# A change to a kernel

A Trainium2 kernel in Tile. Each change is traced through the code before it is run; then its result is given, and at the end why.

## The inputs

From the reference program:

~~~python
D_MODEL = 1024
BATCH = 1
SEQ = 2048
DEPTH = 2
MEM_LEN = 256
MIX_W = D_MODEL
GROUP_W = MIX_W // 4
N_FOX_HEADS = 4
N_SB_HEADS = 4
N_MLA_HEADS = 4
N_MEM_HEADS = 4
HEAD_DIM = GROUP_W // 4
MLA_Q_RANK = 256
MLA_KV_RANK = 128
MLA_NOPE = HEAD_DIM
MLA_ROPE = 32
MLA_V = GROUP_W // N_MLA_HEADS
ROPE_THETA = 10000.0
BLOCK_Q = 128
LN_EPS = 1e-5
RMS_EPS = 1e-6
FOX_FORGET_BIAS_INIT = 3.0
DEEPNORM_ALPHA = (2 * DEPTH) ** 0.25
DEEPNORM_BETA = (8 * DEPTH) ** -0.25
SPLIT_SIZES = (GROUP_W, GROUP_W, GROUP_W, N_FOX_HEADS,
               GROUP_W, GROUP_W, GROUP_W,
               MLA_Q_RANK, MLA_KV_RANK, MLA_ROPE,
               GROUP_W,
               MIX_W)
IN_COLS = sum(SPLIT_SIZES)
kernel_name = 'hybrid_fox_stickbreak_mla_memory_deepnorm'
_drawn_inputs = setup_inputs
def setup_inputs(seed: int = 0) -> dict:
    key = jax.random.key(seed)
    ks = jax.random.split(key, 18)
    f32 = jnp.float32
    nrm = lambda k, shape: jax.random.normal(k, shape, f32)
    return {
        'x': nrm(ks[0], (BATCH, SEQ, D_MODEL)),
        'mem': nrm(ks[1], (BATCH, MEM_LEN, D_MODEL)),
        'ln_in_g': 1.0 + 0.02 * nrm(ks[2], (D_MODEL,)),
        'ln_in_b': 0.02 * nrm(ks[3], (D_MODEL,)),
        'mem_ln_g': 1.0 + 0.02 * nrm(ks[4], (D_MODEL,)),
        'mem_ln_b': 0.02 * nrm(ks[5], (D_MODEL,)),
        'w_in': nrm(ks[6], (DEPTH, D_MODEL, IN_COLS)) * D_MODEL ** -0.5,
        'b_forget': FOX_FORGET_BIAS_INIT + 0.1 * nrm(ks[7], (DEPTH, N_FOX_HEADS)),
        'mla_q_norm_g': 1.0 + 0.02 * nrm(ks[8], (DEPTH, MLA_Q_RANK)),
        'w_mla_q_up': nrm(ks[9], (DEPTH, MLA_Q_RANK, N_MLA_HEADS * (MLA_NOPE + MLA_ROPE))) * MLA_Q_RANK ** -0.5,
        'mla_kv_norm_g': 1.0 + 0.02 * nrm(ks[10], (DEPTH, MLA_KV_RANK)),
        'w_mla_kv_up': nrm(ks[11], (DEPTH, MLA_KV_RANK, N_MLA_HEADS * (MLA_NOPE + MLA_V))) * MLA_KV_RANK ** -0.5,
        'w_mem_kv': nrm(ks[12], (DEPTH, D_MODEL, 2 * GROUP_W)) * D_MODEL ** -0.5,
        'w_out': nrm(ks[13], (DEPTH, MIX_W, D_MODEL)) * (MIX_W ** -0.5 * DEEPNORM_BETA),
        'ln_g': 1.0 + 0.02 * nrm(ks[14], (DEPTH, D_MODEL)),
        'ln_b': 0.02 * nrm(ks[15], (DEPTH, D_MODEL)),
    }
def setup_inputs(seed=0):
    import zlib
    import numpy as np
    out = dict(_drawn_inputs(seed))
    spreads = {}
    factors = {'mem': 3.798,
     'ln_in_g': 2.77,
     'ln_in_b': 2.906,
     'mem_ln_g': 8.0,
     'mem_ln_b': 8.0,
     'b_forget': 64.0,
     'mla_q_norm_g': 8.0,
     'w_mla_q_up': 3.846,
     'mla_kv_norm_g': 8.0,
     'w_mla_kv_up': 3.198,
     'w_mem_kv': 3.494}
    for name, (base, spread) in spreads.items():
        noise = np.random.default_rng([zlib.crc32(name.encode()), seed]).standard_normal(out[name].shape)
        drawn = base * np.exp(spread * noise) if base else spread * noise
        out[name] = __import__('jax').numpy.asarray(drawn.astype(out[name].dtype))
    for name, factor in factors.items():
        out[name] = (out[name] * factor).astype(out[name].dtype)
    return out
~~~

## The kernel

This version passes the check below.

~~~python
import math
from contextlib import ExitStack
import concourse.bass as bass
import concourse.tile as tile
from concourse import bass_isa, mybir
from concourse.masks import make_identity
from concourse._compat import with_exitstack
F16 = mybir.dt.float16
BF16 = mybir.dt.bfloat16
F32 = mybir.dt.float32
I32 = mybir.dt.int32
AF = mybir.ActivationFunctionType
ALU = mybir.AluOpType
AX = mybir.AxisListType
D = 1024
S = 2048
DEPTH = 2
MEM = 256
P = 128
KC = D // P
NT = S // P
NCH = S // 512
LN_EPS = 1e-5
RMS_EPS = 1e-6
ALPHA = (2 * DEPTH) ** 0.25
HEAD_SCALE = 0.125
MLA_SCALE = 96.0 ** -0.5
EXPM = 0x7F800000
NEG = -1.0e38
C_Q = {"fox": 0, "sb": 772, "mem": 1956}
C_K = {"fox": 256, "sb": 1028}
C_V = {"fox": 512, "sb": 1284}
C_F, C_CQ, C_KR, C_G = 768, 1540, 1924, 2212
E20 = 2.0 ** -20
NSC = 240
TOP = 2.0 ** 15
LN_TOP = 15.0 * math.log(2.0)
PLAN = [["sb0"], ["sb1", "lat"], ["fox0"], ["fox1"], ["mla0", "mem0"], ["mla1", "mem1"]]
KCOF = {"fox": 0, "sb": 2, "mla": 4, "mem": 6}
@with_exitstack
def hybrid_kernel(ctx: ExitStack, tc: tile.TileContext, x, mem, ln_in_g, ln_in_b, mem_ln_g, mem_ln_b,
                  w_in, b_forget, mla_q_norm_g, w_mla_q_up, mla_kv_norm_g, w_mla_kv_up, w_mem_kv,
                  w_out, ln_g, ln_b, cos_t, sin_t, cs_d, out):
    nc = tc.nc
    x = x[0]
    mem = mem[0]
    out = out[0]
    def pool(name, bufs, space=None):
        if space is None:
            return ctx.enter_context(tc.tile_pool(name=name, bufs=bufs))
        return ctx.enter_context(tc.tile_pool(name=name, bufs=bufs, space=space))
    cp = pool("cp", 1)
    hp = pool("hp", NCH)
    kp = pool("kp", 5)
    vp = pool("vp", 5)
    qp = pool("qp", 2)
    stp = pool("stp", 2)
    rawp = pool("rawp", 5)
    wp = pool("wp", 6)
    ptp = pool("ptp", 2)
    sbp = pool("sbp", 9)
    phl = pool("phl", 3)
    gp = pool("gp", 2)
    op = pool("op", 1)
    smp = pool("smp", 12)
    sm2 = pool("sm2", 2)
    scp = pool("scp", 1)
    ps_s = pool("ps_s", 2, bass.MemoryType.PSUM)
    ps_o = pool("ps_o", 2, bass.MemoryType.PSUM)
    ps_p = pool("ps_p", 1, bass.MemoryType.PSUM)
    ps_g = pool("ps_g", 1, bass.MemoryType.PSUM)
    dr = pool("dr", 1, bass.MemoryType.DRAM)
    V, A, G, T = nc.vector, nc.scalar, nc.gpsimd, nc.tensor
    dma = nc.sync.dma_start
    dmaT = nc.sync.dma_start_transpose
    uid = [0]
    def nm(s):
        uid[0] += 1
        return f"{s}_{uid[0]}"
    id_bf = cp.tile([P, P], BF16, name="id_bf")
    make_identity(nc, id_bf)
    id_f = cp.tile([P, P], F32, name="id_f")
    make_identity(nc, id_f)
    masks = {}
    for kind, base in (("c", 0), ("s", -1)):
        m = cp.tile([P, P], BF16, name="mask_" + kind)
        G.memset(m, 0.0)
        G.affine_select(m, m, pattern=[[-1, P]], compare_op=ALU.is_ge, fill=NEG, base=base, channel_multiplier=1)
        masks[kind] = m
    sc_all = scp.tile([P, NSC], F32, name="sc_all")
    sc_at = [0]
    def sc_tile(n=1):
        sc_at[0] += n
        assert sc_at[0] <= NSC
        return sc_all[:, sc_at[0] - n:sc_at[0]]
    def pow2(bound, n=1):
        s, u = sc_tile(n), sc_tile(n)
        V.tensor_scalar(bound, bound, 2.0 ** -90, None, op0=ALU.max)
        V.tensor_scalar(s.bitcast(I32), bound.bitcast(I32), EXPM, EXPM, op0=ALU.bitwise_and, op1=ALU.bitwise_xor)
        V.tensor_scalar(u.bitcast(I32), bound.bitcast(I32), EXPM, None, op0=ALU.bitwise_and)
        V.tensor_scalar(s, s, 2.0 ** 13, None, op0=ALU.mult)
        V.tensor_scalar(u, u, 2.0 ** -14, None, op0=ALU.mult)
        return s, u
    def absmax(dst, src):
        V.tensor_reduce(dst, src, axis=AX.X, op=ALU.max, apply_absolute_value=True)
    def allmax(m, n):
        r = smp.tile([P, 8], F32, name=nm("am"), tag="am", bufs=4)
        G.partition_all_reduce(r[:, :n], m[:, :n], P, bass_isa.ReduceOp.max)
        return r
    def split(hi, lo, src, s, eng=0):
        A.activation(hi, src, AF.Copy, scale=s)
        V.scalar_tensor_tensor(lo, src, s, hi, op0=ALU.mult, op1=ALU.subtract)
    def raw_tile():
        return rawp.tile([P, 512], F32, name=nm("raw"), tag="raw")
    def wprep(srcs):
        raws, res = [], []
        m = smp.tile([P, 8], F32, name=nm("wm"), tag="wm", bufs=4)
        for j, src in enumerate(srcs):
            for a in range(2):
                r = raw_tile()
                dma(r.rearrange("p (k n) -> p k n", n=P), src[a * 512:(a + 1) * 512].rearrange("(k p) n -> p k n", p=P))
                absmax(m[:, 2 * j + a:2 * j + a + 1], r)
                raws.append(r)
        n = len(raws)
        V.tensor_reduce(m[:, 7:8], m[:, :n], axis=AX.X, op=ALU.max)
        b = allmax(m[:, 7:8], 1)
        s, u = pow2(b[:, 0:1])
        for j in range(len(srcs)):
            w = wp.tile([P, 2, KC, P], F16, name=nm("w"), tag="w")
            for a in range(2):
                split(w[:, 0, a * 4:a * 4 + 4], w[:, 1, a * 4:a * 4 + 4],
                      raws[2 * j + a].rearrange("p (k n) -> p k n", n=P), s)
            res.append(w)
        return res, s, u
    def bound_gb(g, b, f):
        m = smp.tile([P, 8], F32, name=nm("gb"), tag="gb", bufs=4)
        absmax(m[:, 0:1], g)
        if b is None:
            V.tensor_scalar(m[:, 2:3], m[:, 0:1], f, None, op0=ALU.mult)
        else:
            absmax(m[:, 1:2], b)
            V.tensor_scalar(m[:, 2:3], m[:, 0:1], m[:, 1:2], f, op0=ALU.add, op1=ALU.mult)
        return pow2(m[:, 2:3])
    def rsqrt(v, n):
        y = smp.tile([P, 8], F32, name=nm("ry"), tag="ry", bufs=4)[:, :n]
        t = smp.tile([P, 8], F32, name=nm("rt"), tag="rt", bufs=4)[:, :n]
        V.tensor_scalar(y.bitcast(I32), v.bitcast(I32), 1, None, op0=ALU.logical_shift_right)
        V.tensor_scalar(y.bitcast(I32), y.bitcast(I32), -1.0, float(0x5F3759DF), op0=ALU.mult, op1=ALU.add)
        for _ in range(4):
            V.scalar_tensor_tensor(t, y, 0.5, y, op0=ALU.mult, op1=ALU.mult)
            V.tensor_tensor(t, t, v, op=ALU.mult)
            V.scalar_tensor_tensor(y, t, 1.5, y, op0=ALU.subtract, op1=ALU.mult)
        V.tensor_copy(v, y)
    def granule(name, shape=(P, 1024), dt=F32):
        return sbp.tile(list(shape), dt, name=nm(name), tag="sb")
    def load_gb(g, b, scaled=True):
        t = [granule("gb"), granule("gb")]
        for a, row in zip(t, (g, b)):
            dma(a, row.partition_broadcast(P))
        if not scaled:
            return t, None, None
        s, u = bound_gb(t[0], t[1], 32.0)
        for a in t:
            V.tensor_scalar(a, a, s, None, op0=ALU.mult)
        return t, s, u
    def layer_norm(xs, gb):
        n = len(xs)
        mv = smp.tile([P, 2, 4], F32, name=nm("mv"), tag="mv", bufs=4)
        for t, xt in enumerate(xs):
            st = sm2.tile([P, 2, 6], F32, name=nm("bst"), tag="bst")
            xv = xt.rearrange("p (a f) -> p a f", a=2)
            for a in range(2):
                V.bn_stats(st[:, a], xv[:, a])
            V.bn_aggr(mv[:, :, t], st)
        V.tensor_scalar(mv[:, 1, :n], mv[:, 1, :n], LN_EPS, None, op0=ALU.add)
        rsqrt(mv[:, 1, :n], n)
        for t, xt in enumerate(xs):
            V.scalar_tensor_tensor(xt, xt, mv[:, 0, t:t + 1], gb[0], op0=ALU.subtract, op1=ALU.mult)
            V.scalar_tensor_tensor(xt, xt, mv[:, 1, t:t + 1], gb[1], op0=ALU.mult, op1=ALU.add)
    def to_T(xt, dst, pool_lo):
        hi, lo, both = hl_tile(D)
        A.copy(hi, xt)
        (G if pool_lo else V).tensor_tensor(lo, xt, hi, op=ALU.subtract)
        dmaT(dst, both)
    def mm3(ps, lw, rw, first=True, last=True):
        n = len(lw)
        for k in range(n):
            (lh, ll), (rh, rl) = lw[k], rw[k]
            T.matmul(ps, lh, rh, start=(first and k == 0), stop=False)
            T.matmul(ps, lh, rl, start=False, stop=False)
            T.matmul(ps, ll, rh, start=False, stop=(last and k == n - 1))
    def stack(ps, s, dst, n=512):
        for h in range(2):
            src = ps[h * 64:(h + 1) * 64, :n]
            sh = s if isinstance(s, float) else s[h * 64:(h + 1) * 64]
            A.activation(dst[0:64, h, :n], src, AF.Copy, scale=sh)
            V.scalar_tensor_tensor(dst[64:128, h, :n], src, sh, dst[0:64, h, :n], op0=ALU.mult, op1=ALU.subtract)
    def q_stack(ps, s, dst):
        stack(ps, s, dst[:, :, 0])
        dma(dst[0:64, :, 1], dst[64:128, :, 0])
        dma(dst[64:128, :, 1], dst[0:64, :, 0])
    def wops(w):
        return [(w[:, 0, k], w[:, 1, k]) for k in range(KC)]
    memTd = dr.tile([P, 2, KC, MEM], F16, name="memTd")
    def mem_prologue():
        gb, s, u = load_gb(mem_ln_g, mem_ln_b)
        mt2 = ptp.tile([P, 2, KC, MEM], F16, name=nm("memT"), tag="pt")
        mt = [mt2[:, 0], mt2[:, 1]]
        for t in range(2):
            xt = granule("mx")
            dma(xt, mem[t * P:(t + 1) * P])
            layer_norm([xt], gb)
            to_T(xt, mt2[:, :, :, t * P:(t + 1) * P], True)
        dma(memTd, mt2)
        return s, u
    def scores(kind, h, i, b, qs, ks, qr, kr):
        n = min(1024, (i + 1) * P - 1024 * b)
        ps = ps_s.tile([P, 1024], F32, name=nm("s"), tag="s")
        subs = [(c, min(512, n - 512 * (c - 2 * b))) for c in (2 * b, 2 * b + 1) if n > 512 * (c - 2 * b)]
        j = i % 4
        npass = 3 if kind == "mla" else 2
        for v in range(npass):
            for c, m in subs:
                o = (c - 2 * b) * 512
                last = v == npass - 1 and c != i // 4
                if v < 2:
                    T.matmul(ps[:, o:o + m], qs[:, h, v, j * P:(j + 1) * P], ks[c][:, h, :m],
                             start=(v == 0), stop=last)
                else:
                    T.matmul(ps[:, o:o + m], qr[:, h, j * P:(j + 1) * P], kr[:, c * 4:c * 4 + m // P, :],
                             start=False, stop=last)
        if b == i // 8:
            o = (i - 8 * b) * P
            T.matmul(ps[:, o:o + P], id_bf, masks["s" if kind == "sb" else "c"], start=False, stop=True)
        return ps, n
    def pcol(pt, a, k, kb, j0):
        c1 = 16 + a * kb[1] + k
        if j0:
            return pt[:, c1, :]
        c0 = a * kb[0] + k
        return pt[:, c0:c1 + 1:c1 - c0, :]
    def hl_tile(n):
        t = phl.tile([P, 2048], F16, name=nm("hl"), tag="phl")
        return t[:, :n], t[:, n:2 * n], t[:, :2 * n]
    def emit_T(both, n, pt, j):
        dmaT(pt[:, 16 * j:16 * j + 2 * (n // P), :], both)
    def softmax_tile(kind, h, i, j, qs, ks, qr, kr, fb, sc, nsc, su):
        sm = smp.tile([P, 8], F32, name=nm("sm"), tag="sm", bufs=12)
        nb = i // 8 + 1
        n_all = (i + 1) * P
        at = []
        for b in range(nb):
            ps, n = scores(kind, h, i, b, qs, ks, qr, kr)
            t = granule("sb")[:, :n]
            if kind == "fox":
                V.tensor_tensor_reduce(t, ps[:, :n], fb[b][:, :n], 1.0, -3.0e38, ALU.add, ALU.max, sm[:, b:b + 1])
            else:
                V.tensor_scalar(t, ps[:, :n], 1.0, None, op0=ALU.mult, op1=ALU.max, accum_out=sm[:, b:b + 1])
            at.append(t)
        if nb == 2:
            V.tensor_tensor(sm[:, 0:1], sm[:, 0:1], sm[:, 1:2], op=ALU.max)
        V.tensor_scalar(sm[:, 2:3], sm[:, 0:1], nsc, LN_TOP, op0=ALU.mult, op1=ALU.add)
        col = h * 4 + i % 4
        for b, t in enumerate(at):
            A.activation(t, t, AF.Exp, scale=sc, bias=sm[:, 2:3], accum_out=su[:, b, col:col + 1])
        def half(b, pt):
            t = at[b]
            n = min(1024, n_all - 1024 * b)
            hi, lo, both = hl_tile(n)
            A.copy(hi, t)
            (G if j else V).tensor_tensor(lo, t, hi, op=ALU.subtract)
            emit_T(both, n, pt, j)
        return half
    def stick_tile(h, i, j, qs, ks, sc, nsc):
        carry = [None]
        def half(b, pt):
            ps, n = scores("sb", h, i, b, qs, ks, None, None)
            keep, w = granule("kp")[:, :n], granule("sg")[:, :n]
            A.activation(keep, ps[:, :n], AF.Sigmoid, scale=nsc)
            A.activation(w, ps[:, :n], AF.Sigmoid, scale=sc)
            cy = TOP if carry[0] is None else carry[0]
            V.tensor_tensor_scan(keep[:, ::-1], keep[:, ::-1], keep[:, ::-1], cy, op0=ALU.mult, op1=ALU.bypass)
            G.tensor_scalar(w[:, n - 1:n], w[:, n - 1:n], cy, 1.0, op0=ALU.mult, op1=ALU.mult)
            G.tensor_tensor(w[:, :n - 1], w[:, :n - 1], keep[:, 1:n], op=ALU.mult)
            if b:
                ct = smp.tile([P, 8], F32, name=nm("cy"), tag="cy", bufs=8)
                V.tensor_copy(ct[:, 0:1], keep[:, 0:1])
                carry[0] = ct[:, 0:1]
            hi, lo, both = hl_tile(n)
            A.copy(hi, w)
            V.tensor_tensor(lo, w, hi, op=ALU.subtract)
            emit_T(both, n, pt, j)
        return half
    def gate_sig(w, u, c, hops_c):
        ps = ps_g.tile([P, 512], F32, name=nm("pg"), tag="g")
        mm3(ps, wops(w), hops_c)
        sg = gp.tile([P, 512], F32, name=nm("sg"), tag="sg")
        A.activation(sg, ps, AF.Sigmoid, scale=u)
        V.scalar_tensor_tensor(sg, ps, 2.0 ** -50, sg, op0=ALU.mult, op1=ALU.mult)
        return sg
    def gate_tanh(w, u2, c, hops_c):
        ps = ps_g.tile([P, 512], F32, name=nm("pg"), tag="g")
        mm3(ps, wops(w), hops_c)
        sg = gp.tile([P, 512], F32, name=nm("sg"), tag="sg")
        A.activation(sg, ps, AF.Tanh, scale=u2)
        V.scalar_tensor_tensor(sg, sg, 1.0, ps, op0=ALU.add, op1=ALU.mult)
        return sg
    def norm_gate(sg, su, nb):
        if nb == 2:
            V.tensor_tensor(su[:, 0], su[:, 0], su[:, 1], op=ALU.add)
        V.reciprocal(su[:, 0], su[:, 0])
        rx = stp.tile([P, 4, 2, 64], F32, name=nm("rx"), tag="hilo")
        A.activation(rx, su[:, 0].rearrange("p (h t o) -> p t h o", h=2, o=1).broadcast_to([P, 4, 2, 64]),
                     AF.Copy, scale=2.0 ** -36)
        rb = ps_g.tile([P, 512], F32, name=nm("rb"), tag="g")
        for t in range(4):
            T.transpose(rb[:, t * P:(t + 1) * P], rx[:, t].rearrange("p h d -> p (h d)"), id_f)
        V.tensor_tensor(sg, sg, rb, op=ALU.mult)
    def half_sum(o, og, h):
        own, other = (o[h * 64:(h + 1) * 64], o[64 - h * 64:128 - h * 64])
        dst = og[h * 64:(h + 1) * 64]
        A.copy(dst, other)
        V.tensor_tensor(dst, own, dst, op=ALU.add)
    def emit_g(og, sg, dst):
        G.tensor_tensor(og, og, sg, op=ALU.mult)
        for u in range(2):
            src = og[:, u * 256:(u + 1) * 256]
            gh = op.tile([P, 2, 256], F16, name=nm("gh"), tag="gh")
            A.copy(gh[:, 0], src)
            G.tensor_tensor(gh[:, 1], src, gh[:, 0], op=ALU.subtract)
            dma(dst[:, :, u * 256:(u + 1) * 256], gh)
    def layer(l, hT, s_h, u_h, s_m, u_m, ah):
        gd = dr.tile([KC, P, 2, S], F16, name=f"gd{l}")
        fds = dr.tile([2, 2, S], F32, name=f"fds{l}")
        ctd = dr.tile([NCH, P, 3, 2, 512], F16, name=f"ctd{l}")
        krd = dr.tile([P, NT, P], F16, name=f"krd{l}")
        fd = dr.tile([4, S], F32, name=f"fd{l}")
        fld = dr.tile([4, S], F32, name=f"fld{l}")
        U_G = sc_tile(8)
        W = w_in[l]
        info = {}
        def hops(c, kcs=range(KC)):
            return [(hT[c][:, 0, k, :], hT[c][:, 1, k, :]) for k in kcs]
        def htile(c, t):
            return [(hT[c][:, 0, k, t * P:(t + 1) * P], hT[c][:, 1, k, t * P:(t + 1) * P]) for k in range(KC)]
        def S_of(s, u, s_x, u_x):
            S_, U_ = sc_tile(), sc_tile()
            V.tensor_scalar(S_, s, s_x, E20, op0=ALU.mult, op1=ALU.mult)
            V.tensor_scalar(U_, u, u_x, 2.0 ** 20, op0=ALU.mult, op1=ALU.mult)
            return S_, U_
        def latent():
            gqk = raw_tile()[:, :384]
            dma(gqk[:, 0:256], mla_q_norm_g[l].partition_broadcast(P))
            dma(gqk[:, 256:384], mla_kv_norm_g[l].partition_broadcast(P))
            s_cq, u_cq = bound_gb(gqk[:, 0:256], None, 16.0)
            s_ck, u_ck = bound_gb(gqk[:, 256:384], None, 16.0)
            V.tensor_scalar(gqk[:, 0:256], gqk[:, 0:256], s_cq, None, op0=ALU.mult)
            V.tensor_scalar(gqk[:, 256:384], gqk[:, 256:384], s_ck, None, op0=ALU.mult)
            (w1, w2), s1, u1 = wprep([W[:, C_CQ:C_CQ + P], W[:, C_CQ + P:C_CQ + 2 * P]])
            (w3,), s3, u3 = wprep([W[:, C_CQ + 2 * P:C_CQ + 3 * P]])
            rawt = raw_tile()[:, :288].rearrange("p (k n) -> p k n", n=36)
            dma(rawt[:, :, 0:32], W[:, C_KR:C_KR + 32].rearrange("(k p) n -> p k n", p=P))
            dma(rawt[:, :, 32:36], W[:, C_F:C_F + 4].rearrange("(k p) n -> p k n", p=P))
            m = smp.tile([P, 8], F32, name=nm("wm"), tag="wm", bufs=4)
            absmax(m[:, 0:1], rawt.rearrange("p k n -> p (k n)"))
            b = allmax(m, 1)
            s4, u4 = pow2(b[:, 0:1])
            w4 = kp.tile([P, 2, KC, 36], F16, name=nm("w4"), tag="k")
            split(w4[:, 0], w4[:, 1], rawt, s4)
            uu = sc_tile(2)
            V.tensor_scalar(uu[:, 0:1], u1, u_h, None, op0=ALU.mult)
            V.tensor_scalar(uu[:, 1:2], u3, u_h, None, op0=ALU.mult)
            S_kr, U_kr = S_of(s4, u4, s_h, u_h)
            u_f = sc_tile()
            V.tensor_scalar(u_f, u4, u_h, None, op0=ALU.mult)
            info["lat"] = (s_cq, u_cq, s_ck, u_ck, S_kr, U_kr)
            for c in range(NCH):
                raws = [granule("craw", (P, 2, 384)) for _ in range(2)]
                raw = [raws[t // 2][:, t % 2] for t in range(4)]
                kf = op.tile([P, 4, 36], F32, name=nm("kf"), tag="kf")
                ss = smp.tile([P, 8], F32, name=nm("ss"), tag="ss", bufs=4)
                for t in range(4):
                    ps = ps_p.tile([P, 512], F32, name=nm("pl"), tag="p")
                    ho = htile(c, t)
                    for w, o, n in ((w1, 0, 128), (w2, 128, 128), (w3, 256, 128), (w4, 384, 36)):
                        mm3(ps[:, o:o + n], ho, [(w[:, 0, k], w[:, 1, k]) for k in range(KC)])
                    A.copy(raw[t], ps[:, :384])
                    A.copy(kf[:, t], ps[:, 384:420])
                    junk = stp.tile([P, 256], F32, name=nm("junk"), tag="hilo")
                    A.activation(junk, ps[:, 0:256], AF.Square, scale=uu[:, 0:1], accum_out=ss[:, 2 * t:2 * t + 1])
                    A.activation(junk[:, :128], ps[:, 256:384], AF.Square, scale=uu[:, 1:2],
                                 accum_out=ss[:, 2 * t + 1:2 * t + 2])
                ssv = ss.rearrange("p (t a) -> p a t", a=2)
                V.tensor_scalar(ssv[:, 0], ssv[:, 0], 1.0 / 256, RMS_EPS, op0=ALU.mult, op1=ALU.add)
                V.tensor_scalar(ssv[:, 1], ssv[:, 1], 1.0 / 128, RMS_EPS, op0=ALU.mult, op1=ALU.add)
                rsqrt(ss, 8)
                V.tensor_scalar(ssv[:, 0], ssv[:, 0], uu[:, 0:1], None, op0=ALU.mult)
                V.tensor_scalar(ssv[:, 1], ssv[:, 1], uu[:, 1:2], None, op0=ALU.mult)
                cT = ptp.tile([P, 3, 2, 512], F16, name=nm("cT"), tag="pt")
                for t in range(4):
                    V.scalar_tensor_tensor(raw[t][:, 0:256], raw[t][:, 0:256], ss[:, 2 * t:2 * t + 1],
                                           gqk[:, 0:256], op0=ALU.mult, op1=ALU.mult)
                    V.scalar_tensor_tensor(raw[t][:, 256:384], raw[t][:, 256:384], ss[:, 2 * t + 1:2 * t + 2],
                                           gqk[:, 256:384], op0=ALU.mult, op1=ALU.mult)
                    hl = phl.tile([P, 3, 2, P], F16, name=nm("chl"), tag="phl")
                    rv = raw[t].rearrange("p (b n) -> p b n", b=3)
                    A.copy(hl[:, :, 0], rv)
                    V.tensor_tensor(hl[:, :, 1], rv, hl[:, :, 0], op=ALU.subtract)
                    dmaT(cT.rearrange("p b a s -> p (b a) s")[:, :, t * P:(t + 1) * P],
                         hl.rearrange("p b a n -> p (b a n)"))
                dma(ctd[c], cT)
                kt = phl.tile([P, 4, P], F16, name=nm("krt"), tag="phl")
                x1, x2 = kf[:, :, 0:16], kf[:, :, 16:32]
                cst = op.tile([P, 2, 4, 16], F32, name=nm("cst"), tag="gh")
                dma(cst[:, 0], cos_t[:, 4 * c:4 * c + 4])
                dma(cst[:, 1], sin_t[:, 4 * c:4 * c + 4])
                cb, sb_ = cst[:, 0], cst[:, 1]
                rt = stp.tile([P, 4, 4, 16], F32, name=nm("rrt"), tag="hilo")
                V.tensor_tensor(rt[:, :, 0], x1, cb, op=ALU.mult)
                V.tensor_tensor(rt[:, :, 1], x2, sb_, op=ALU.mult)
                V.tensor_tensor(rt[:, :, 2], x1, sb_, op=ALU.mult)
                V.tensor_tensor(rt[:, :, 3], x2, cb, op=ALU.mult)
                V.tensor_tensor(rt[:, :, 0], rt[:, :, 0], rt[:, :, 1], op=ALU.subtract)
                V.tensor_tensor(rt[:, :, 1], rt[:, :, 2], rt[:, :, 3], op=ALU.add)
                rr = rt[:, :, 0:2].rearrange("p t a d -> p t (a d)")
                A.activation(kt[:, :, 0:32], rr, AF.Copy, scale=E20)
                V.scalar_tensor_tensor(kt[:, :, 64:96], rr, E20, kt[:, :, 0:32], op0=ALU.mult, op1=ALU.subtract)
                V.tensor_copy(kt[:, :, 32:64], kt[:, :, 0:32])
                V.tensor_copy(kt[:, :, 96:128], kt[:, :, 64:96])
                krT = phl.tile([P, 4, P], F16, name=nm("krT"), tag="phl")
                dmaT(krT, kt.rearrange("p t d -> p (t d)"))
                dma(krd[:, 4 * c:4 * c + 4], krT)
                pf = ps_p.tile([P, 512], F32, name=nm("pf"), tag="p")
                for t in range(4):
                    T.transpose(pf[0:4, t * P:(t + 1) * P], kf[:, t, 32:36], id_f)
                fl = stp.tile([4, 512], F32, name=nm("fl"), tag="hilo")
                A.activation(fl, pf[0:4], AF.Copy, scale=u_f[0:4])
                dma(fld[:, c * 512:(c + 1) * 512], fl)
                yield
        def mla_up(p):
            s_cq, u_cq, s_ck, u_ck, S_kr, U_kr = info["lat"]
            rq = raw_tile()[:, :384].rearrange("p (k h d) -> p k h d", k=2, h=2)
            dma(rq.rearrange("p k h d -> p k (h d)"),
                w_mla_q_up[l][:, p * 192:(p + 1) * 192].rearrange("(k p) n -> p k n", p=P))
            rk = raw_tile()[:, :256].rearrange("p (h t d) -> p h t d", h=2, t=2)
            dma(rk.rearrange("p h t d -> p (h t d)"), w_mla_kv_up[l][:, p * 256:(p + 1) * 256])
            m = smp.tile([P, 8], F32, name=nm("wm"), tag="wm", bufs=4)
            absmax(m[:, 0:1], rq.rearrange("p k h d -> p (k h d)"))
            absmax(m[:, 1:2], rk.rearrange("p h t d -> p (h t d)"))
            b = allmax(m, 2)
            ss, us = pow2(b[:, 0:2], 2)
            w = wp.tile([P, 2048], F16, name=nm("w"), tag="w")
            wq = w[:, 0:1024].rearrange("p (a k n) -> p a k n", a=2, k=2)
            wk = w[:, 1024:1536].rearrange("p (a t n) -> p a t n", a=2, t=2)
            for lo, hi, at, d in ((0, 64, 0, 64), (64, 96, 128, 32), (80, 96, 192, 32), (64, 80, 208, 32)):
                n = hi - lo
                for k in range(2):
                    o = at - 192 if at >= 192 else 0
                    base = min(at, 192)
                    dst = [wq[:, a, k, base:base + 2 * d].rearrange("p (h d) -> p h d", h=2)[:, :, o:o + n] for a in range(2)]
                    split(dst[0], dst[1], rq[:, k, :, lo:hi], ss[:, 0:1])
            for t in range(2):
                dst = [wk[:, a, t].rearrange("p (h d) -> p h d", h=2) for a in range(2)]
                split(dst[0], dst[1], rk[:, :, t], ss[:, 1:2])
            S_q, U_q = S_of(ss[:, 0:1], us[:, 0:1], s_cq, u_cq)
            S_k, U_k = S_of(ss[:, 1:2], us[:, 1:2], s_ck, u_ck)
            a_n, a_r, sc, nsc = (sc_tile() for _ in range(4))
            V.tensor_scalar(a_n, S_kr, U_k, 1.0, op0=ALU.mult, op1=ALU.min)
            V.tensor_scalar(a_n, a_n, E20, None, op0=ALU.mult)
            V.tensor_scalar(a_r, S_k, U_kr, 1.0, op0=ALU.mult, op1=ALU.min)
            V.tensor_scalar(a_r, a_r, E20, None, op0=ALU.mult)
            V.tensor_tensor(sc, U_k, U_kr, op=ALU.max)
            V.tensor_scalar(sc, sc, U_q, MLA_SCALE, op0=ALU.mult, op1=ALU.mult)
            return wq, wk, a_n, a_r, sc, nsc, U_k
        def mla_chunk(c, wq, wk, a_n, a_r, qs):
            cT = []
            for b in range(3):
                t = raw_tile().bitcast(F16).rearrange("p (a s) -> p a s", a=2)
                dma(t, ctd[c, :, b])
                cT.append((t[:, 0], t[:, 1]))
            ps = ps_p.tile([P, 512], F32, name=nm("pk"), tag="p")
            mm3(ps, [(wk[:, 0, 0], wk[:, 1, 0])], cT[2:])
            kst = kp.tile([P, 2, 512], F16, name=nm("k"), tag="k")
            stack(ps, E20, kst)
            ps = ps_p.tile([P, 512], F32, name=nm("pq"), tag="p")
            mm3(ps, [(wq[:, 0, k, 0:128], wq[:, 1, k, 0:128]) for k in range(2)], cT[:2])
            q_stack(ps, a_n, qs)
            cs = raw_tile()
            dma(cs, cs_d[:, c * 512:(c + 1) * 512])
            ps = ps_p.tile([P, 512], F32, name=nm("pr"), tag="p")
            mm3(ps, [(wq[:, 0, k, 128:256], wq[:, 1, k, 128:256]) for k in range(2)], cT[:2])
            V.tensor_tensor(cs, ps, cs, op=ALU.mult)
            rr = stp.tile([64, 512], F32, name=nm("rr"), tag="hilo")
            V.tensor_tensor(rr, cs[0:64], cs[64:128], op=ALU.add)
            qr = wp.tile([P, 2, 512], F16, name=nm("qr"), tag="w")
            for h in range(2):
                src = rr[h * 32:(h + 1) * 32]
                A.activation(qr[0:32, h], src, AF.Copy, scale=a_r[h * 32:(h + 1) * 32])
                V.scalar_tensor_tensor(qr[32:64, h], src, a_r[h * 32:(h + 1) * 32], qr[0:32, h],
                                       op0=ALU.mult, op1=ALU.subtract)
            dma(qr[64:128], qr[0:64])
            ps = ps_p.tile([P, 512], F32, name=nm("pv"), tag="p")
            for t in range(4):
                mm3(ps[:, t * P:(t + 1) * P], [tuple(x[:, t * P:(t + 1) * P] for x in cT[2])],
                    [(wk[:, 0, 1], wk[:, 1, 1])])
            return kst, qr, v_evac(ps)
        def v_evac(ps):
            vt = vp.tile([P, 4, 2, P], F16, name=nm("v"), tag="v")
            src = ps.rearrange("p (a d) -> p a d", d=64)
            dv = vt.rearrange("p t h d -> p (t h) d")
            A.activation(dv[:, :, 0:64], src, AF.Copy, scale=E20)
            V.scalar_tensor_tensor(dv[:, :, 64:128], src, E20, dv[:, :, 0:64], op0=ALU.mult, op1=ALU.subtract)
            return vt
        def forget():
            f_all = ptp.tile([4, S], F32, name=nm("fall"), tag="pt")
            dma(f_all, fld)
            bf = scp.tile([4, 1], F32, name=nm("bf"), tag=nm("bf"))
            dma(bf, b_forget[l].rearrange("(h o) -> h o", o=1))
            A.activation(f_all, f_all, AF.Identity, bias=bf)
            t = ptp.tile([4, S], F32, name=nm("ft"), tag="pt")
            A.activation(t, f_all, AF.Abs)
            A.activation(t, t, AF.Exp, scale=-1.0)
            A.activation(t, t, AF.Ln, bias=1.0)
            V.scalar_tensor_tensor(f_all, f_all, 0.0, t, op0=ALU.min, op1=ALU.subtract)
            V.tensor_tensor_scan(f_all, f_all, f_all, 0.0, op0=ALU.add, op1=ALU.bypass)
            dma(fd, f_all)
        U_V = [None] * KC
        u_g8 = sc_tile(8)
        def gate_w(kc):
            (w,), s, u = wprep([W[:, C_G + kc * P:C_G + (kc + 1) * P]])
            V.tensor_scalar(u_g8[:, kc:kc + 1], u, u_h, None, op0=ALU.mult)
            u2 = sc_tile()
            V.tensor_scalar(u2, u_g8[:, kc:kc + 1], 0.5, None, op0=ALU.mult)
            return w, u2
        def pair(kind, p):
            kc = KCOF[kind] + p
            ks, vs = [], []
            kr = None
            if kind == "mla":
                wq, wk, a_n, a_r, sc, nsc, U_v = mla_up(p)
                kr = granule("kr", (P, NT, P), F16)
                dma(kr, krd)
            else:
                (wq,), sq, uq = wprep([W[:, C_Q[kind] + p * P:C_Q[kind] + (p + 1) * P]])
                S_q, U_q = S_of(sq, uq, s_h, u_h)
                if kind == "mem":
                    (wk,), sk, uk = wprep([w_mem_kv[l][:, p * P:(p + 1) * P]])
                    (wv,), sv, uv = wprep([w_mem_kv[l][:, 256 + p * P:256 + (p + 1) * P]])
                    sx, ux = s_m, u_m
                else:
                    (wk,), sk, uk = wprep([W[:, C_K[kind] + p * P:C_K[kind] + (p + 1) * P]])
                    (wv,), sv, uv = wprep([W[:, C_V[kind] + p * P:C_V[kind] + (p + 1) * P]])
                    sx, ux = s_h, u_h
                S_k, U_k = S_of(sk, uk, sx, ux)
                S_v, U_v = S_of(sv, uv, sx, ux)
                sc, nsc = sc_tile(), sc_tile()
                V.tensor_scalar(sc, U_q, U_k, HEAD_SCALE, op0=ALU.mult, op1=ALU.mult)
            V.tensor_scalar(nsc, sc, -1.0, None, op0=ALU.mult)
            U_V[kc] = U_v
            if kind == "fox":
                isc = sc_tile()
                V.tensor_scalar(isc, S_q, S_k, -8.0, op0=ALU.mult, op1=ALU.mult)
                if p == 0:
                    forget()
                f2 = stp.tile([32, P], F32, name=nm("f2"), tag="hilo")
                dma(f2, fd[2 * p:2 * p + 2, :].rearrange("h (r n) -> (h r) n", n=P))
                V.tensor_scalar(f2, f2, isc[0:32], None, op0=ALU.mult)
                dma(fds[p].rearrange("h (r n) -> (h r) n", n=P), f2)
            if kind == "mem":
                mT2 = ptp.tile([P, 2, KC, MEM], F16, name=nm("memT"), tag="pt")
                dma(mT2, memTd)
                mT = [mT2[:, 0], mT2[:, 1]]
                mo = [(mT[0][:, k], mT[1][:, k]) for k in range(KC)]
                ps = ps_p.tile([P, 512], F32, name=nm("pk"), tag="p")
                mm3(ps[:, :MEM], wops(wk), mo)
                km = kp.tile([P, 2, 512], F16, name=nm("k"), tag="k")
                stack(ps, E20, km, MEM)
                vm = vp.tile([P, 4, 2, P], F16, name=nm("v"), tag="v")
                ps = ps_p.tile([P, 512], F32, name=nm("pv"), tag="p")
                for t in range(2):
                    mm3(ps[:, t * P:(t + 1) * P], [(a[:, t * P:(t + 1) * P], b[:, t * P:(t + 1) * P]) for a, b in mo], wops(wv))
                src = ps[:, :256].rearrange("p (a d) -> p a d", d=64)
                dv = vm.rearrange("p t h d -> p (t h) d")[:, 0:4]
                A.activation(dv[:, :, 0:64], src, AF.Copy, scale=E20)
                V.scalar_tensor_tensor(dv[:, :, 64:128], src, E20, dv[:, :, 0:64], op0=ALU.mult, op1=ALU.subtract)
            wg, u2 = gate_w(kc)
            for c in range(NCH):
                qs = qp.tile([P, 2, 2, 512], F16, name=nm("q"), tag="q")
                qr = None
                if kind == "mla":
                    kst, qr, vt = mla_chunk(c, wq, wk, a_n, a_r, qs)
                    ks.append(kst)
                    vs.append(vt)
                else:
                    if kind != "mem":
                        ps = ps_p.tile([P, 512], F32, name=nm("pk"), tag="p")
                        mm3(ps, wops(wk), hops(c))
                        kst = kp.tile([P, 2, 512], F16, name=nm("k"), tag="k")
                        stack(ps, E20, kst)
                        ks.append(kst)
                    ps = ps_p.tile([P, 512], F32, name=nm("pq"), tag="p")
                    mm3(ps, wops(wq), hops(c))
                    q_stack(ps, E20, qs)
                    if kind != "mem":
                        ps = ps_p.tile([P, 512], F32, name=nm("pv"), tag="p")
                        for t in range(4):
                            mm3(ps[:, t * P:(t + 1) * P], htile(c, t), wops(wv))
                        vs.append(v_evac(ps))
                if kind == "sb":
                    sg = gate_sig(wg, u_g8[:, kc:kc + 1], c, hops(c))
                else:
                    sg = gate_tanh(wg, u2, c, hops(c))
                og = op.tile([P, 512], F32, name=nm("og"), tag="og")
                if kind != "sb":
                    su = smp.tile([P, 2, 8], F32, name=nm("su"), tag="su", bufs=4)
                for h in range(2):
                    o = ps_o.tile([P, 512], F32, name=nm("o"), tag="o")
                    if kind == "mem":
                        ps = ps_s.tile([P, 1024], F32, name=nm("s"), tag="s")
                        for j in range(4):
                            for v in range(2):
                                T.matmul(ps[:, j * 256:(j + 1) * 256], qs[:, h, v, j * P:(j + 1) * P], km[:, h, :MEM],
                                         start=(v == 0), stop=(v == 1))
                        psv = ps.rearrange("p (j k) -> p j k", j=4)
                        sm = sm2.tile([P, 8], F32, name=nm("smm"), tag="smm")
                        V.tensor_reduce(sm[:, 0:4], psv, axis=AX.X, op=ALU.max)
                        V.tensor_scalar(sm[:, 4:8], sm[:, 0:4], nsc, LN_TOP, op0=ALU.mult, op1=ALU.add)
                        pe = granule("pe", (P, 4, MEM))
                        for j in range(4):
                            A.activation(pe[:, j], psv[:, j], AF.Exp, scale=sc, bias=sm[:, 4 + j:5 + j],
                                         accum_out=su[:, 0, h * 4 + j:h * 4 + j + 1])
                        hl = phl.tile([P, 2, 4, MEM], F16, name=nm("hl"), tag="phl")
                        A.copy(hl[:, 0], pe)
                        (G if h else V).tensor_tensor(hl[:, 1], pe, hl[:, 0], op=ALU.subtract)
                        pt = ptp.tile([P, 2, 4, 2, P], F16, name=nm("pt"), tag="pt")
                        dmaT(pt.rearrange("p a j k q -> p (a j k) q"), hl.rearrange("p a j n -> p (a j n)"))
                        for n, (a, k) in enumerate(((0, 0), (1, 0), (1, 1), (0, 1))):
                            r0, r1 = (64 * k, 64 * k + 64) if a else (0, 128)
                            T.matmul(o[r0:r1], vm[:, k, h, 0:r1 - r0], pt[:, a, :, k, :], start=(n == 0), stop=(n == 3))
                        half_sum(o, og, h)
                        continue
                    fb = []
                    if kind == "fox":
                        for b in range(c // 2 + 1):
                            n = min(1024, (c + 1) * 512 - 1024 * b)
                            f = granule("fb")
                            dma(f[:, :n], fds[p, h:h + 1, b * 1024:b * 1024 + n].partition_broadcast(P))
                            fb.append(f)
                    for g in (2 * c, 2 * c + 1):
                        nb = (2 * g + 1) // 8 + 1
                        halves = []
                        for j in range(2):
                            i = 2 * g + j
                            if kind == "sb":
                                halves.append(stick_tile(h, i, j, qs, ks, sc, nsc))
                            else:
                                halves.append(softmax_tile(kind, h, i, j, qs, ks, qr, kr, fb, sc, nsc, su))
                        nk = 2 * g + 2
                        oc = (g % 2) * 256
                        bs = list(range(nb - 1, -1, -1)) if kind == "sb" else list(range(nb))
                        seq = []
                        for b in bs:
                            kk = range(8 * b, min(nk, 8 * b + 8))
                            seq.append([(1, k) for k in kk] + [(0, k) for k in kk])
                        full = (0, 8 * bs[0])
                        seq[0].remove(full)
                        seq[0].insert(0, full)
                        total, n = sum(len(q) for q in seq), 0
                        for b, sq in zip(bs, seq):
                            pt = ptp.tile([P, 32, P], F16, name=nm("pt"), tag="pt")
                            kb = [min(8, 2 * g + 1 + j - 8 * b) for j in range(2)]
                            for f in halves:
                                f(b, pt)
                            for a, k in sq:
                                j0 = 0 if k <= 2 * g else 1
                                r0, r1 = (64 * (k % 2), 64 * (k % 2) + 64) if a else (0, 128)
                                n += 1
                                T.matmul(o[r0:r1, oc + j0 * P:oc + 256], vs[k // 4][:, k % 4, h, 0:r1 - r0],
                                         pcol(pt, a, k % 8, kb, j0),
                                         start=(n == 1), stop=(n == total))
                    half_sum(o, og, h)
                if kind != "sb":
                    norm_gate(sg, su, 2 if kind != "mem" and c >= 2 else 1)
                emit_g(og, sg, gd[kc, :, :, c * 512:(c + 1) * 512])
                yield
        for group in PLAN:
            gens = [latent() if g == "lat" else pair(g[:-1], int(g[-1])) for g in group]
            for _ in range(NCH):
                for g in gens:
                    next(g)
        for kc in range(KC):
            V.tensor_scalar(U_G[:, kc:kc + 1], U_V[kc], u_g8[:, kc:kc + 1], 2.0 ** 35, op0=ALU.mult, op1=ALU.mult)
        last = l == DEPTH - 1
        s_n = u_n = None
        if last:
            gb = load_gb(ln_g[l], ln_b[l], False)[0]
        else:
            o_at, sc_at[0] = sc_at[0], 16
            gb, s_n, u_n = load_gb(ln_g[l], ln_b[l])
            al = alpha_of(u_n)
            assert sc_at[0] <= 32
            sc_at[0] = o_at
        mx = smp.tile([P, 2, 8], F32, name=nm("wmx"), tag="wmx", bufs=1)
        for k in range(KC):
            for a in range(2):
                r = raw_tile()
                dma(r, w_out[l][k * P:(k + 1) * P, a * 512:(a + 1) * 512])
                absmax(mx[:, a, k:k + 1], r)
        V.tensor_tensor(mx[:, 0], mx[:, 0], mx[:, 1], op=ALU.max)
        V.tensor_tensor(mx[:, 0], mx[:, 0], U_G, op=ALU.mult)
        V.tensor_reduce(mx[:, 1, 0:1], mx[:, 0], axis=AX.X, op=ALU.max)
        b = allmax(mx[:, 1], 1)
        s_o, u_o = pow2(b[:, 0:1])
        fk = sc_tile(8)
        V.tensor_scalar(fk, U_G, s_o, None, op0=ALU.mult)
        wo = []
        for k in range(KC):
            if k < 4:
                if k % 2 == 0:
                    w2 = ptp.tile([P, 2, 2, D], F16, name=nm("wo"), tag="pt")
                w = w2[:, k % 2]
            else:
                w = granule("wo", (P, 2, D), F16)
            for a in range(2):
                r = raw_tile()
                dma(r, w_out[l][k * P:(k + 1) * P, a * 512:(a + 1) * 512])
                split(w[:, 0, a * 512:(a + 1) * 512], w[:, 1, a * 512:(a + 1) * 512], r, fk[:, k:k + 1])
            wo.append(w)
        hTn = None
        ahn = None
        if not last:
            hTn = [None] * NCH
            ahn = dr.tile([S, D], F32, name=f"ah{l + 1}")
        def load_gc(c2):
            gc = [wp.tile([P, KC, 256], F16, name=nm("gc"), tag="w") for _ in range(2)]
            for a in range(2):
                dma(gc[a], gd[:, :, a, c2 * 256:(c2 + 1) * 256].rearrange("k p t -> p k t"))
            return gc
        gcs = load_gc(0)
        for c2 in range(NT // 2):
            gc, ys = gcs, []
            for t in range(2):
                ts_ = slice((2 * c2 + t) * P, (2 * c2 + t + 1) * P)
                yt = granule("yt")
                dma(yt, ah[ts_, :])
                ps = ps_s.tile([P, 1024], F32, name=nm("y"), tag="s")
                for k in range(KC):
                    for a, b2 in ((0, 0), (0, 1), (1, 0)):
                        for n in range(2):
                            T.matmul(ps[:, n * 512:(n + 1) * 512], gc[a][:, k, t * P:(t + 1) * P],
                                     wo[k][:, b2, n * 512:(n + 1) * 512],
                                     start=(k == 0 and a == 0 and b2 == 0), stop=(k == KC - 1 and a == 1))
                V.scalar_tensor_tensor(yt, ps, u_o, yt, op0=ALU.mult, op1=ALU.add)
                ys.append(yt)
            if c2 + 1 < NT // 2:
                gcs = load_gc(c2 + 1)
            layer_norm(ys, gb)
            for t in range(2):
                tt = 2 * c2 + t
                if last:
                    dma(out[tt * P:(tt + 1) * P, :], ys[t])
                else:
                    finish_h(ys[t], tt, al, hTn, ahn, pool_lo=True)
        if last:
            return None
        return hTn, s_n, u_n, ahn
    def alpha_of(u):
        al = sc_tile()
        V.tensor_scalar(al, u, ALPHA, None, op0=ALU.mult)
        return al
    def finish_h(yt, tt, al, hTn, ahn, pool_lo=False):
        c, j = tt // 4, tt % 4
        if j == 0:
            hTn[c] = hp.tile([P, 2, KC, 512], F16, name=nm("hT"), tag="hT")
        to_T(yt, hTn[c][:, :, :, j * P:(j + 1) * P], pool_lo)
        A.activation(yt, yt, AF.Copy, scale=al)
        dma(ahn[tt * P:(tt + 1) * P, :], yt)
    gb, s_h, u_h = load_gb(ln_in_g, ln_in_b)
    al = alpha_of(u_h)
    hT = [None] * NCH
    ah = dr.tile([S, D], F32, name="ah0")
    for t2 in range(NT // 2):
        xs = [granule("xt") for _ in range(2)]
        for t in range(2):
            dma(xs[t], x[(2 * t2 + t) * P:(2 * t2 + t + 1) * P, :])
        layer_norm(xs, gb)
        for t in range(2):
            finish_h(xs[t], 2 * t2 + t, al, hT, ah, pool_lo=True)
    s_m, u_m = mem_prologue()
    for l in range(DEPTH):
        sc_at[0] = 32
        r = layer(l, hT, s_h, u_h, s_m, u_m, ah)
        if r is not None:
            hT, s_h, u_h, ah = r
_INS = ['x', 'mem', 'ln_in_g', 'ln_in_b', 'mem_ln_g', 'mem_ln_b', 'w_in', 'b_forget', 'mla_q_norm_g',
        'w_mla_q_up', 'mla_kv_norm_g', 'w_mla_kv_up', 'w_mem_kv', 'w_out', 'ln_g', 'ln_b']
_OUTS = [((1, 2048, 1024), 'float32')]
def _rope_tables():
    import numpy as np
    half = 16
    inv = (10000.0 ** (-np.arange(half) / half)).astype(np.float32)
    ang = np.arange(S, dtype=np.float32)[:, None] * inv[None, :]
    cos = np.cos(ang.astype(np.float64)).astype(np.float32)
    sin = np.sin(ang.astype(np.float64)).astype(np.float32)
    tok = lambda a: np.ascontiguousarray(a.reshape(NT, P, half).transpose(1, 0, 2))
    c2 = np.concatenate([cos, cos], axis=1).T
    s2 = np.concatenate([-sin, sin], axis=1).T
    return tok(cos), tok(sin), np.ascontiguousarray(np.concatenate([c2, c2, s2, s2], axis=0))
def kernel(**inputs):
    import numpy as _np
    import concourse.bacc as _bacc
    import concourse.tile as _tile
    from concourse import mybir as _mybir
    from concourse.bass_utils import run_bass_kernel_spmd as _run
    nc = _bacc.Bacc("TRN2", target_bir_lowering=False, num_devices=1)
    arrays, args = {}, []
    named = [(f"in_{n}_dram", _np.ascontiguousarray(inputs[n])) for n in _INS]
    named += list(zip(("cos_t", "sin_t", "cs_d"), _rope_tables()))
    for name, a in named:
        arrays[name] = a
        args.append(nc.dram_tensor(name, a.shape, _mybir.dt.from_np(a.dtype), kind="ExternalInput").ap())
    for i, (shape, dtype) in enumerate(_OUTS):
        dt = _mybir.dt.from_np(_np.dtype(dtype))
        args.append(nc.dram_tensor(f"out_{i}_dram", shape, dt, kind="ExternalOutput").ap())
    with _tile.TileContext(nc, schedule_with_timeline_sim=True) as tc:
        hybrid_kernel(tc, *args)
    r = _run(nc, [arrays], core_ids=[0])
    got = tuple(r.results[0][f"out_{i}_dram"] for i in range(len(_OUTS)))
    return got[0]
~~~

## The check

Each version is built for the chip and then run in the instruction-level simulator with its race detector on. The run must end, and the outputs must be finite and agree with the reference within bounds. A version can fail by a data race, a semaphore race, a deadlock, NaN or inf, wrong values, a read of memory that it has not written, or a refusal by the build. The simulator fills memory that was never written with NaN and refuses most reads of bytes that still belong to an earlier tile. Tile gives a tile its slot at its first write; tiles of one tag take their slots in the order in which the code first writes them, while other ready work may be reordered; a deadlock over slots is found when the kernel is built. The race detector takes semaphore waits and drains, with what follows from them, as order. Queue order serves between TensorE's matmuls and transposes, except in the row-tile case below; on another engine it does not order a compute instruction's write after an earlier compute instruction's read, whatever the distance. It also counts as data races, when nothing orders them, two engines on one PSUM bank and 32-partition quadrant, reads included; two matmuls from different row tiles of one tiling mode into one bank and quadrant; and two Pool instructions in which different Q7 cores both read or both write the same 16 partitions, the cores being counted from each operand's start partition. A wait on an engine's compute instruction covers its earlier compute instructions. Most reads of SBUF or PSUM bytes last written under another tensor's name are refused, padding included.

## Change 1, to the kernel above

~~~diff
--- before.py
+++ after.py
@@ -54,11 +54,11 @@
     kp = pool("kp", 5)
     vp = pool("vp", 5)
     qp = pool("qp", 2)
-    stp = pool("stp", 2)
+    stp = pool("stp", 1)
     rawp = pool("rawp", 5)
-    wp = pool("wp", 6)
+    wp = pool("wp", 7)
     ptp = pool("ptp", 2)
-    sbp = pool("sbp", 9)
+    sbp = pool("sbp", 8)
     phl = pool("phl", 3)
     gp = pool("gp", 2)
     op = pool("op", 1)
@@ -66,8 +66,8 @@
     sm2 = pool("sm2", 2)
     scp = pool("scp", 1)
     ps_s = pool("ps_s", 2, bass.MemoryType.PSUM)
-    ps_o = pool("ps_o", 2, bass.MemoryType.PSUM)
-    ps_p = pool("ps_p", 1, bass.MemoryType.PSUM)
+    ps_o = pool("ps_o", 1, bass.MemoryType.PSUM)
+    ps_p = pool("ps_p", 2, bass.MemoryType.PSUM)
     ps_g = pool("ps_g", 1, bass.MemoryType.PSUM)
     dr = pool("dr", 1, bass.MemoryType.DRAM)
     V, A, G, T = nc.vector, nc.scalar, nc.gpsimd, nc.tensor
@@ -309,10 +309,10 @@
         if nb == 2:
             V.tensor_tensor(su[:, 0], su[:, 0], su[:, 1], op=ALU.add)
         V.reciprocal(su[:, 0], su[:, 0])
-        rx = stp.tile([P, 4, 2, 64], F32, name=nm("rx"), tag="hilo")
+        rx = op.tile([P, 4, 2, 64], F32, name=nm("rx"), tag="rx")
         A.activation(rx, su[:, 0].rearrange("p (h t o) -> p t h o", h=2, o=1).broadcast_to([P, 4, 2, 64]),
                      AF.Copy, scale=2.0 ** -36)
-        rb = ps_g.tile([P, 512], F32, name=nm("rb"), tag="g")
+        rb = ps_s.tile([P, 1024], F32, name=nm("rb"), tag="s")[:, :512]
         for t in range(4):
             T.transpose(rb[:, t * P:(t + 1) * P], rx[:, t].rearrange("p h d -> p (h d)"), id_f)
         V.tensor_tensor(sg, sg, rb, op=ALU.mult)
~~~

### Trace

1. The diff, hunk by hunk.
   - `stp` goes from 2 buffers to 1 (tag `hilo`, largest tile 2048 B per partition).
   - `wp` goes from 6 to 7 (tag `w`, 4096 B).
   - `sbp` goes from 9 to 8 (tag `sb`, 4096 B).
   - `ps_o` goes from 2 to 1 (tag `o`, one bank).
   - `ps_p` goes from 1 to 2 (tag `p`, one bank).
   - In `norm_gate`, `rx` moves from `stp`/`hilo` to `op`/`rx`, [P,4,2,64] F32, 2048 B, one buffer.
   - `rb` moves from `ps_g`/`g` to the first 512 columns of a [P,1024] tile in `ps_s`/`s`.

2. SBUF space. `stp` loses 2048, `wp` gains 4096, `sbp` loses 4096, and the new tag in `op` adds 2048. The sum is −2048 + 4096 − 4096 + 2048 = 0 bytes per partition, so the footprint equals that of the passing kernel.

3. PSUM space. `ps_s` takes 2 × 4096 B = 4 banks, `ps_o` 1, `ps_p` 2, `ps_g` 1. The sum is 8, and the Trainium skill's PSUM page gives 8 banks of 2 KiB per partition. It fits exactly.

4. `stp` at one buffer. Can one `hilo` tile still be needed when a later one is first written?
   - `junk` is written by two activations and never read. The next `junk` comes one t later.
   - `rt` is last read through `rr` in the `kt[:, :, 64:96]` line, before `fl` is made.
   - `fl` ends with `dma(fld[...], fl)`. `f2` is loaded, scaled and stored with nothing between.
   - `rr` in `mla_chunk` ends inside the `for h in range(2)` loop over `qr`, and no `hilo` tile starts before that.
   
   At most one is live at any first write, and no `yield` falls inside such a span. One buffer suffices.

5. `wp` at seven. Group `["sb1", "lat"]` is the heaviest. The first trip of `sb1` leaves `wq`, `wk`, `wv`, `wg` live through chunk 3. `latent` then adds `w1`, `w2`, `w3`, live through its own four chunks (`w4` sits in `kp`). That makes 7 live, and 7 buffers hold them. The old 6 is one short of this count: there, `w3` would have had to wait for an `sb1` weight's last reader, work later in the code. With seven, `w3` waits only on weights of `sb0`, all of whose readers come earlier, so nothing in the new version rests on such a reordering. In `mla0`+`mem0`, `mla` holds its `w` and `wg`, and `mem` adds `wq`, `wk`, `wv`, `wg`: 6 at setup. The output phase uses 2 + 2 `gc` tiles.

6. `sbp` at eight, counting granules live at each first write.
   - Start: `gb` 2 + `xt` 2 = 4, with the next pair needing only earlier work done.
   - `fox`, chunk 3: `fb` 2, and `at` 2 for each of two j, total 6. The next `g` starts after both `half` calls of the last `b`.
   - `mla`: `kr` 1 + 4 scores = 5; `mem` adds `pe` while only `kr` remains from `mla`.
   - `sb1`+`lat`: `keep` and `w` are consumed inside `half`; `craw` takes 2 per chunk and ends before the `yield`.
   - Output: `load_gb` 2, `wo` for k = 4..7 gives 4, and `ys` 2. Total 8.
   
   The last is exactly full. Does trip c2 = 1 need a slot whose release lies later? Its first `yt` load waits for `ys[0]` of trip 0, last touched by `dma(ahn[...], yt)` (or `dma(out[...])` in the last layer), both earlier in code and dependent on nothing from trip 1. The same holds at c2 = 7. Overlap is lost; no cycle forms.

7. `ps_o` at one. `o` is made per head, and `half_sum(o, og, h)` reads it before the next head's tile is first written. No `yield` lies inside the h loop, so the interleaved `mla0` and `mem0` never hold two. The second head's first matmul must wait for the `A.copy` and `V.tensor_tensor` of `half_sum`, which Tile orders through the slot release. Could that matmul be needed earlier by those reads? They read only the first head's `o`, so the wait ends.

8. `ps_p` at two. Each `pk`, `pq`, `pr`, `pv`, `pl`, `pf` now has a second bank, and consumption stays in code order. An extra slot takes away no release, and distinct tiles occupy distinct banks, so a TensorE write beside a reader of the other tile meets no collision.

9. `rx` in `op`. The name `op` in `norm_gate` is the pool of the outer function; `op=ALU...` is only a keyword. One activation writes all of `rx` (broadcast over 64), and four `T.transpose` calls read it. The next `rx` belongs to a later chunk or the other generator, after those reads. One buffer closes. An fp32 SBUF input to a transpose with the fp32 `id_f` is the same operand pair as before.

10. `rb` in `ps_s`. When it is first written, are two `s` tiles still waiting on something after it? For `fox` and `mla`, each score tile's last PSUM reader is the `V.tensor_scalar` or `V.tensor_tensor_reduce` in `softmax_tile`; for `mem`, the four Exp activations. All precede `norm_gate`. So a slot frees, and after `V.tensor_tensor(sg, sg, rb, ...)` it frees again for the next scores.

11. Bytes and bits of `rb`. The four transposes write columns 0:512, one bank, and VectorE reads exactly those. The slot's second bank is untouched and never read under `rb`. The next tenant `scores` opens each bank with `start=(v == 0)` and reads only `ps[:, :n]`, which its `subs` cover; the `mem` tenant writes all 1024 columns, and the `y` tenant opens both banks. Could its write to the second bank race an older reader of the slot? The first `rb` transpose waits on the old tile's release, and the TensorE write follows it in issue order, which the PSUM page says is how PSUM writes land. That closes it. The VectorE multiply has one PSUM input, `rb`, with `sg` in SBUF, within that page's limit of one.

12. Weighing. No step leaves a fault standing. The riskiest new access is the second `yt` load in the output phase, taking the eighth of eight `sb` slots; it is closed by `dma(ahn[tt * P:(tt + 1) * P, :], yt)` coming before the next trip's load. The values are computed by unchanged arithmetic, so the expectation is that this version builds, runs and agrees.

Verdict before the run: it passes the check (chance of passing: 92 in 100).

### Result

The version passed the check.

## Why change 1 passed

A near version deadlocked:

~~~text
DeadlockException: Deadlock detected!
Tile w_484_3155 (needed by I-3156, InstActivation from kernel.py::110) is waiting for a slot of tag 'w' of pool 'wp' (bufs=6); all of that tag's slots are held by w_404_2659, w_409_2681, w_414_2701, w_419_2727, w_478_3130, w_479_3135.
Tile raw_830_6725 (needed by I-6726, InstDMACopy from kernel.py::120) is waiting for a slot of tag 'raw' of pool 'rawp' (bufs=5); all of that tag's slots are held by raw_469_3088, raw_481_3141, raw_482_3144, raw_825_6703, raw_826_6706.
Tile pl_497_3388 (needed by I-3389, InstMatmult from kernel.py::188) is waiting for a slot of tag 'p' of pool 'ps_p' (bufs=2); all of that tag's slots are held by pl_493_3184, pl_495_3286.
[cut]
~~~

From that version to this one:

~~~diff
--- before.py
+++ after.py
@@ -55,9 +55,9 @@
     vp = pool("vp", 5)
     qp = pool("qp", 2)
-    stp = pool("stp", 2)
+    stp = pool("stp", 1)
     rawp = pool("rawp", 5)
-    wp = pool("wp", 6)
+    wp = pool("wp", 7)
     ptp = pool("ptp", 2)
-    sbp = pool("sbp", 9)
+    sbp = pool("sbp", 8)
     phl = pool("phl", 3)
     gp = pool("gp", 2)
@@ -67,6 +67,7 @@
     scp = pool("scp", 1)
     ps_s = pool("ps_s", 2, bass.MemoryType.PSUM)
-    ps_o = pool("ps_o", 2, bass.MemoryType.PSUM)
+    ps_o = pool("ps_o", 1, bass.MemoryType.PSUM)
     ps_p = pool("ps_p", 2, bass.MemoryType.PSUM)
+    ps_g = pool("ps_g", 1, bass.MemoryType.PSUM)
     dr = pool("dr", 1, bass.MemoryType.DRAM)
     V, A, G, T = nc.vector, nc.scalar, nc.gpsimd, nc.tensor
@@ -292,5 +293,5 @@
         return half
     def gate_sig(w, u, c, hops_c):
-        ps = ps_p.tile([P, 512], F32, name=nm("pg"), tag="p")
+        ps = ps_g.tile([P, 512], F32, name=nm("pg"), tag="g")
         mm3(ps, wops(w), hops_c)
         sg = gp.tile([P, 512], F32, name=nm("sg"), tag="sg")
@@ -299,5 +300,5 @@
         return sg
     def gate_tanh(w, u2, c, hops_c):
-        ps = ps_p.tile([P, 512], F32, name=nm("pg"), tag="p")
+        ps = ps_g.tile([P, 512], F32, name=nm("pg"), tag="g")
         mm3(ps, wops(w), hops_c)
         sg = gp.tile([P, 512], F32, name=nm("sg"), tag="sg")
@@ -309,8 +310,8 @@
             V.tensor_tensor(su[:, 0], su[:, 0], su[:, 1], op=ALU.add)
         V.reciprocal(su[:, 0], su[:, 0])
-        rx = stp.tile([P, 4, 2, 64], F32, name=nm("rx"), tag="hilo")
+        rx = op.tile([P, 4, 2, 64], F32, name=nm("rx"), tag="rx")
         A.activation(rx, su[:, 0].rearrange("p (h t o) -> p t h o", h=2, o=1).broadcast_to([P, 4, 2, 64]),
                      AF.Copy, scale=2.0 ** -36)
-        rb = ps_p.tile([P, 512], F32, name=nm("rb"), tag="p")
+        rb = ps_s.tile([P, 1024], F32, name=nm("rb"), tag="s")[:, :512]
         for t in range(4):
             T.transpose(rb[:, t * P:(t + 1) * P], rx[:, t].rearrange("p h d -> p (h d)"), id_f)
~~~

The tightest place is tag `w` in group `["sb1", "lat"]`: `wq`, `wk`, `wv`, `wg` of `sb1` plus `w1`, `w2`, `w3` make 7. `wp = pool("wp", 7)` holds them, so `w3` waits only on `sb0` work.

In the near version `w_484_3155`, by its place likely `w3`, waits with bufs=6. Its holders fit `sb1`'s four weights plus `w1`, `w2`. Tiles `pl_493_3184` and `pl_495_3286` hold both `p` slots, since `mm3` with `w1` opens each before `w3` is needed. Later `pk`, `pq`, `pv` and, there, the gates all use tag `p` and queue behind `pl_497_3388`, so no `sb1` weight is released.

The passing kernel also had six. There the gate used tag `g`: its matmuls of chunks 1 to 3 could run past the blocked `pl` tiles, though `pk`, `pq` and `pv` could not. `sg` of chunk 2 reuses chunk 0's slot, and the matmuls of chunk 3 need no `sg`, so `wg` could be released and `w3` placed.

This version keeps that path, with which the kernel above passed at six, and adds the seventh slot; seven slots with the gates in tag `p` are not run. The deciding rule, slots at first write in code order per tag, is Tile's; the message shows the holders. The deadlocked build gives no program.

On a chip. No chip run of this version is shown, and a pass in the simulator leaves that open.

The trace in hindsight. The forecast was right. The "6 at setup" of step 5 is one too high, on the safe side, since `mem` reads `wk` and `wv` before its `wg` is first written. Step 5 decided it: it counted 7 live `w` tiles, saw that "The old 6 is one short of this count", and showed that with seven the `w3` wait falls on earlier work. The near version's message confirms that shortage. Step 5 did not say what let six pass before: the gate's own tag `g`, which lets `wg` be released early. The pass settles the full counts for the build: 8 `sb` granules in step 6, one `o` slot in step 7, and `rb` in tag `s` in steps 10 and 11. No step rested on left-out lines.

To carry over. When pool sizes or tags change around interleaved generators, count the weights both hold, and check that each waiting tile's slot is released by work that does not queue, in another tag, behind the tile's own readers.
